# A change to a kernel

A Trainium2 kernel in raw Bass. Each change is traced through the code before it is run; then its result is given, and at the end why.

## The inputs

From the reference program:

~~~python
D_MODEL = 1024
BATCH = 1
SEQ = 512
DEPTH = 1
DEC_BATCH = 8
DEC_SEQ = 4
PAST_LEN = 256
PAGE_SIZE = 128
N_META = 16
EPS = 1e-6
D_FF = 2816
NH_M = 4
DH_M = D_MODEL // NH_M
D_M = NH_M * DH_M
CONV_W = 4
CHUNK_M = 64
NH_D = 8
DH_D = D_MODEL // (2 * NH_D)
DK_D = 2 * DH_D
DV_D = 2 * DH_D
D_D = NH_D * DV_D
ROT_DIM = DH_D // 4
ROPE_THETA = 500000.0
Q_BLOCK = 128
IN_WIDTHS = (D_M, D_M, NH_M, NH_M, NH_D * DK_D, NH_D * DK_D, D_D, D_MODEL, D_MODEL)
N_IN = sum(IN_WIDTHS)
kernel_name = "mlstm_diffattn_gated_hybrid_step"
~~~

The reference program's inputs, by name, type and shape:

~~~text
x_prompt: float32 [1, 512, 1024]
x_sample: float32 [8, 4, 1024]
cache_k: float32 [1, 20, 128, 8, 128]
cache_v: float32 [1, 20, 128, 8, 128]
page_table: int32 [8, 2]
state_C: float32 [1, 8, 4, 256, 256]
state_n: float32 [1, 8, 4, 256]
state_m: float32 [1, 8, 4]
state_conv: float32 [1, 8, 3, 1024]
meta_tokens: float32 [16, 1024]
ffn1_norm: float32 [1, 1024]
ffn1_w_gate: float32 [1, 1024, 2816]
ffn1_w_up: float32 [1, 1024, 2816]
ffn1_w_down: float32 [1, 2816, 1024]
mix_norm: float32 [1, 1024]
w_in: float32 [1, 1024, 7176]
conv_w: float32 [1, 4, 1024]
conv_b: float32 [1, 1024]
w_mq: float32 [1, 4, 256, 256]
w_mk: float32 [1, 4, 256, 256]
w_mv: float32 [1, 4, 256, 256]
b_igate: float32 [1, 4]
b_fgate: float32 [1, 4]
mlstm_norm: float32 [1, 4, 256]
lambda_q1: float32 [1, 64]
lambda_k1: float32 [1, 64]
lambda_q2: float32 [1, 64]
lambda_k2: float32 [1, 64]
subln: float32 [1, 128]
w_proj_a: float32 [1, 1024, 1024]
w_proj_b: float32 [1, 1024, 1024]
w_out: float32 [1, 1024, 1024]
ffn2_norm: float32 [1, 1024]
ffn2_w_gate: float32 [1, 1024, 2816]
ffn2_w_up: float32 [1, 1024, 2816]
ffn2_w_down: float32 [1, 2816, 1024]
final_norm: float32 [1024]
~~~

## The kernel

This version passes the check below. Parts that the changes do not touch are left out, as marked.

~~~python
from contextlib import ExitStack
import numpy as np
import concourse.bass as bass
from concourse import mybir
D = 1024
SEQ, NMETA, NB, DSEQ = 512, 16, 8, 4
PAST, PAGE = 256, 128
DFF = 2816
HM, DHM = 4, 256
HD, DHD = 8, 64
ROT, THETA = 16, 500000.0
EPS = 1e-6
LAMBDA_INIT = 0.2
NP_ = SEQ + NMETA
NS = NB * DSEQ
T = NP_ + NS
H2 = T // 2
DT = D // 128
FT = DFF // 128
KD = FT // 2
# ... lines 21 to 28 left out
EXT = 3 + NP_ + NB * 7
# ... lines 30 to 33 left out
C_BM = C_BLK + NS
C_SEL = C_BM + NB
# ... lines 36 to 39 left out
C_EPS = C_M1 + 1
C_N = C_EPS + 1
# ... lines 42 to 53 left out
    half = ROT // 2
# ... lines 55 to 81 left out
def build(nc, ins, outs, const_ap):
# ... lines 83 to 89 left out
    with ctx:
        cursor = [16512]
        def at(name, shape, dt, offset=None):
            size = int(np.prod(shape[1:])) * 4
            if offset is None:
                offset = cursor[0]
                cursor[0] += (size + 31) // 32 * 32
            return nc.alloc_sbuf_tensor_at(name, shape, dt, offset=offset)
# ... lines 98 to 100 left out
        slots = cursor[0]
# ... lines 102 to 104 left out
        slots_end = cursor[0]
        con = at("con", [128, C_N], f32)
        ones = at("ones", [128, 128], f32)
        gcol = at("gcol", [128, G_N], f32)
        tA = at("tA", [128, T], f32)
        tB = at("tB", [128, T], f32)
        rstd = at("rstd", [128, T], f32)
        small = at("small", [128, 64], f32)
        R = cursor[0]
# ... lines 114 to 123 left out
        TB4 = DT * T * 4
        RQ = R + EXT * DT * 4 + TB4
        E = at("E", [128, DT, EXT], f32, R)
        cc = at("cc", [128, DT, T], f32, R + EXT * DT * 4)
        qm = at("qm", [128, DT, T], f32, RQ)
# ... lines 129 to 131 left out
        RW = RV + 6 * D * 4
        rows = at("rows", [HM, 5, T], f32, RW)
# ... lines 134 to 139 left out
        gw = at("gw", [128, DT, 36], f32, RQ)
        gw_hi = at("gw_hi", [128, DT, 36], f32r, RQ + 1152)
        gw_lo = at("gw_lo", [128, DT, 36], f32r, RQ + 2304)
        sconv = at("sconv", [24, D], f32, RQ + 4096)
        cvt = at("cvt", [128, DT, 27], f32, slots + 24576)
        cvo = at("cvo", [27, D], f32, slots + 24576 + 1024)
        xs = at("xs", [128, DT, NS], f32, slots + 24576 + 1024 + 4096)
        Cb = at("Cb", [128, 4, 2, DHM], f32, slots)
        CT = at("CT", [128, 2, 2, DHM], f32, slots + 8192)
        kwb = at("kwb", [128, NB, DHM], f32, slots + 12288)
        nst = at("nst", [NB, HM, DHM], f32, slots + 20480)
        nrow = at("nrow", [NS, DHM], f32, slots + 24576)
        cpo = at("cpo", [128, 2, DHM], f32, slots + 25600)
        npo = at("npo", [1, D], f32, slots + 27648)
        assert slots + 27648 + 4096 <= slots_end
# ... lines 155 to 160 stand in the diff
               for i in range(3)]
        qz = at("qz", [128, 2, 2, T], f32, R + 2 * TB4 + 4 * NP_ * 4)
        assert (4 * NP_ + 4 * T) * 4 <= TB4
        Qbd = at("Qbd", [128, NB, HD, 64], f32, R + 2 * TB4)
# ... lines 165 to 169 left out
        KT = [[at(f"KT{b}{i}", [128, 4, PAST + NS], f32, o) for i, o in enumerate(where)] for b, where in
              enumerate(((slots + 24576, slots + 24576 + KT4), (R - 256 - 3 * T * 4, RW + 3328)))]
        assert slots + 24576 + 2 * KT4 <= slots_end and KT4 <= 3 * T * 4 and 3328 + KT4 <= 5 * T * 4
        o_hi = at("o_hi", [128, DT, T], f32r, R + TB4)
        o_lo = at("o_lo", [128, DT, T], f32r, R + 2 * TB4)
        m_hi = at("m_hi", [128, DT, T], f32r, R)
        m_lo = at("m_lo", [128, DT, T], f32r, RV)
        assert RW + 5 * T * 4 + 2048 + 64 <= REND, (RW + 5 * T * 4 + 2112, REND)
        assert R + 2 * FT * T * 4 <= REND
        ps = ctx.enter_context(nc.psum_tensor("ps", [128, 8, 512], f32))
# ... lines 180 to 185 left out
        gsub = small[:, 25:26]
# ... lines 187 to 201 left out
        def sem(name):
            return ctx.enter_context(nc.semaphore(name))
# ... lines 204 to 208 left out
        ring_full, ring_act, ring_dve = sem("ring_full"), sem("ring_act"), sem("ring_dve")
        evac = [sem(f"evac{s}") for s in range(2)]
        tile_hi, tile_lo, om_prod = sem("tile_hi"), sem("tile_lo"), sem("om_prod")
# ... lines 212 to 229 left out
        p_qkv = two_tiles("qkv", 3 * DT // 2, win, OFF_QKV)
# ... lines 231 to 244 left out
        def load(sp, p, j, s):
# ... lines 246 to 249 left out
            sp.dma_start(raw[s][:, 0:p.nk, :], panel(p.w[s], p.row[s], p.nk, col)).then_inc(loaded[s], 16)
# ... lines 251 to 254 left out
        def split_lo(v, p, j, s):
            v.wait_ge(hi_done[s], j + p.before)
            v.tensor_tensor(w_lo[s][:, 0:p.nk, :], raw[s][:, 0:p.nk, :],
                            w_hi[s][:, 0:p.nk, :].bitcast(f32), ALU.subtract).then_inc(lo_done[s], 1)
        def product(pe, p, j, s, bank, x_hi, x_lo, k0=0, first=True, last=True):
# ... lines 260 to 268 left out
        def two(bank):
            return ps[:, bank:bank + 2, 0:H2]
        def tok(t):
            return t.rearrange("p (b n) -> p b n", b=2)
        def dyn(t, j):
            return t[:, bass.ds(j, 1), :].rearrange("p o (b n) -> p (o b) n", b=2)
# ... lines 275 to 296 left out
        jobs, first_job = [], {}
# ... lines 298 to 308 left out
        def ring_done(eng, n):
            eng.wait_ge(ring_act if jobs[n] == "a" else ring_dve, jobs[:n + 1].count(jobs[n]))
# ... lines 311 to 313 left out
        def ring_wait(eng, n):
            eng.wait_ge(ring_full, n + 1)
            return ring_bank(n)
        def wide(bank, rows_, cols):
            return ps[0:rows_, bank:bank + 2, :].rearrange("p b n -> p (b n)")[:, 0:cols]
# ... lines 319 to 324 left out
        stored = sem("stored")
        st_state = [sem(f"st_state{i}") for i in range(4)]
        st_k = [sem(f"st_k{i}") for i in range(2)]
        st_c = sem("st_c")
        ones_ready, lam_row, lam_exp, lam_neg = sem("ones_ready"), sem("lam_row"), sem("lam_exp"), sem("lam_neg")
        sq_ready, sq_used, rstd_ready = sem("sq_ready"), sem("sq_used"), sem("rstd_ready")
        xt_ready, xhi_ready, xlo_done = sem("xt_ready"), sem("xhi_ready"), sem("xlo_done")
        gw_zero, ghi, glo, gates_full, gates_read = (sem("gw_zero"), sem("ghi"), sem("glo"), sem("gates_full"),
                                                     sem("gates_read"))
        xs_ready, cvt_ready, conv_ready, c_ready = sem("xs_ready"), sem("cvt_ready"), sem("conv_ready"), sem("c_ready")
        row_arg, row_fun, m_ready = sem("row_arg"), sem("row_fun"), sem("m_ready")
        qs_ready, kwb_ready = sem("qs_ready"), sem("kwb_ready")
# ... lines 337 to 343 stand in the diff
        rot_ready, qz_ready, s_full, max_ready, e_ready = (sem("rot_ready"), sem("qz_ready"), sem("s_full"),
                                                           sem("max_ready"), sem("e_ready"))
        a_ready, at_full, at_ready, o_full, o_ready = (sem("a_ready"), sem("at_full"), sem("at_ready"),
                                                       sem("o_full"), sem("o_ready"))
        qbd_ready, smax_ready, sp_ready = sem("qbd_ready"), sem("smax_ready"), sem("sp_ready")
        osq_ready, ofac_ready, on_ready, ohi_ready = sem("osq_ready"), sem("ofac_ready"), sem("on_ready"), sem("ohi_ready")
        t2 = [tA, tB]
# ... lines 351 to 353 left out
        def _(sp):
            xp = ins["x_prompt"][0]
            sp.dma_start(con[:, :], const_ap[:, 0:C_N]).then_inc(in_c, 16)
# ... lines 357 to 370 left out
            sp.dma_start(vecs[G_SUB:G_SUB + 1, :], ins["subln"]).then_inc(in_small, 16)
# ... lines 372 to 401 left out
            sp.dma_start(conv_prompt[0, 0], cvo[0:3, :]).then_inc(stored, 16)
            sp.dma_start(conv_sample[0].rearrange("b j d -> (b j) d"), cvo[3:27, :]).then_inc(stored, 16)
            sp.wait_ge(m_ready, 1)
            with nc.allow_non_contiguous_dma(reason="a few words"):
                sp.dma_start(m_prompt[0].rearrange("a h -> h a"), mout[:, 0:1]).then_inc(stored, 16)
                sp.dma_start(m_sample[0].rearrange("b h -> h b"), mout[:, 1:9]).then_inc(stored, 16)
            begin(sp, "states")
            sp.wait_ge(stored, 64)
# ... lines 410 to 424 left out
            sp.dma_start(n_sample[0], nst[:, :, :]).then_inc(stored, 16)
            for h in range(HM):
                sp.wait_ge(c_fin, h + 1)
                sp.dma_start(C_prompt[0, 0, h].rearrange("(v p) k -> p v k", p=128), cpo[:, :, :]).then_inc(st_c, 16)
            sp.wait_ge(n_fin, 1)
            sp.dma_start(n_prompt[0].rearrange("a h d -> a (h d)"), npo[:, :]).then_inc(stored, 16)
            for i in range(4):
                sp.wait_ge(st_state[i], 16 * len(pairs) // 4)
            sp.wait_ge(st_c, 16 * HM)
            sp.wait_ge(stored, 16 * 6)
# ... lines 435 to 440 left out
            for part in range(2):
                for i, (t0, n) in enumerate(BLOCKS):
                    ring_done(sp, first_job["rotary"] + 16 + 6 * part + i)
                    if part == 0:
                        dst = v_prompt[0, 0, t0:t0 + n] if i < 5 else v_sample[0].rearrange("b t h d -> (b t) h d")
                        sp.dma_start(dst.rearrange("t h d -> t (h d)"), vtok[0:n, i, :]).then_inc(stored, 16)
# ... lines 447 to 482 left out
            for t in range(5):
                ring_done(sp, first_job["last"] + t)
                if t == 0:
                    sp.dma_start(y_prompt[0, 0:96, :], xtok[16:112, 0, :]).then_inc(stored, 16)
                elif t < 4:
                    sp.dma_start(y_prompt[0, 112 * t - 16:112 * t + 96, :], xtok[:, t, :]).then_inc(stored, 16)
                else:
                    sp.dma_start(y_prompt[0, 432:512, :], xtok[0:80, 4, :]).then_inc(stored, 16)
# ... lines 491 to 493 left out
        def _(pe):
# ... lines 495 to 630 left out
            def state_q(n):
                h, b = pairs[n]
                pe.wait_ge(ct_ready, n + 1)
                for vt in range(2):
                    for kt in range(2):
                        c0 = NS * (2 * h + vt) + DSEQ * b
# ... lines 637 to 639 left out
            for n, (h, b) in enumerate(pairs):
# ... lines 641 to 643 left out
                for vt in range(2):
                    for kt in range(2):
                        c0 = kt * DHM + vt * 128
# ... lines 647 to 660 left out
            for half in range(2):
                mm = pe.matmul(ps[0:NB, 4 + half, :], con[0:NS, C_BM:C_BM + NB],
                               ktok[0:NS, 5, 512 * half:512 * half + 512], start=True, stop=True)
            mm.then_inc(nn_full, 1)
            for h in range(HM):
                if h >= 1:
                    pe.wait_ge(c_fin, h)
                for vt in range(2):
                    for blk in range(5):
                        nt = 128
                        mm = pe.matmul(ps[:, 7, DHM * vt:DHM * vt + DHM],
                                       vtok[0:nt, blk, DHM * h + 128 * vt:DHM * h + 128 * vt + 128],
                                       ktok[0:nt, blk, DHM * h:DHM * h + DHM], start=blk == 0, stop=blk == 4)
# ... lines 674 to 676 left out
                for blk in range(5):
                    nt = BLOCKS[blk][1]
                    mm = pe.matmul(ps[0:1, 4 + half, :], ones[0:nt, 0:1],
                                   ktok[0:nt, blk, 512 * half:512 * half + 512], start=blk == 0, stop=blk == 4)
# ... lines 681 to 697 stand in the diff
                        mm = pe.matmul(out, km[:, 2 * h + k, t0:t0 + nt], qm[:, 2 * h + k, q0:q0 + nq],
                                       start=k == 0, stop=k == 1)
                    return mm
                score(ps[:, 0, 0:SPLIT], 0, 0, SPLIT)
# ... lines 702 to 704 left out
                    nq = NP_ - t0 if blk < 5 else NS
                    pe.wait_ge(p_ready, 6 * h + max(blk - 1, 1))
                    score(ps[0:nt, (blk + 1) % 2, 0:nq], blk, t0, nq).then_inc(sc_full, 1)
                if h >= 1:
# ... lines 709 to 714 stand in the diff
                        if blk == 5:
                            out = ps[:, b + 1, NP_ - SPLIT:T - SPLIT]
                            pe.matmul(out, w, P6[0:nt, WOFF[5]:WOFF[5] + NS], start=False, stop=True,
                                      skip_group_check=True)
# ... lines 719 to 727 left out
                            pe.matmul(ps[:, b, t0:SPLIT], w, P6[0:nt, WOFF[blk]:WOFF[blk] + SPLIT - t0],
                                      start=blk == 0, stop=True, skip_group_check=True)
                        q0 = max(t0, SPLIT)
                        pe.matmul(ps[:, b + 1, q0 - SPLIT:NP_ - SPLIT], w,
# ... lines 732 to 737 stand in the diff
                        mm = pe.matmul(ps[:, half, 0:H2], ones[:, :], tC[:, o, half * H2:(half + 1) * H2],
                                       start=o == 0, stop=o == 1, skip_group_check=True)
                mm.then_inc(ssh_full, 1)
# ... lines 741 to 751 left out
            n = first_job["rotary"]
            for i in range(2 * DT):
                ring_free(pe, n)
                for half in range(2):
                    mm = pe.matmul(ps[:, ring_bank(n) + half, 0:H2], con[:, C_ROT:C_ROT + 128],
                                   qkv[:, i, half * H2:(half + 1) * H2], start=True, stop=True)
# ... lines 758 to 768 left out
            def scores(g):
# ... lines 770 to 779 left out
                for m in range(2):
# ... lines 781 to 788 left out
                    c0 = q0 if i < 4 else 248
# ... lines 790 to 911 left out
        def _(act):
            def copy(out, in_, scale=1.0):
                return act.activation(out, in_, ACT.Copy, scale=scale)
# ... lines 915 to 917 left out
            def norm(r, final=False):
                for i in range(DT):
                    if i >= 2:
                        act.wait_ge(sq_used, DT * r + i - 1)
                    act.activation(t2[i % 2][:, :], X[:, i, :], ACT.Square).then_inc(sq_ready, 1)
                act.wait_ge(sq_used, DT * (r + 1))
                act.activation(tok(rstd[:, :]), two(4), ACT.Ln, bias=con[:, C_EPS:C_EPS + 1],
                               scale=1.0 / D).then_inc(rstd_ready, 1)
                act.wait_ge(rstd_ready, 2 * r + 1)
                act.activation(rstd[:, :], rstd[:, :], ACT.Exp, scale=-0.5).then_inc(rstd_ready, 1)
                if not final:
                    for i in range(DT):
                        act.wait_ge(xt_ready, DT * r + i + 1)
                        copy(xn_hi[:, i, :], t2[i % 2][:, :]).then_inc(xhi_ready, 1)
            def gated(p, func, to_hi):
                act.activation(small[0:1, 60:61], con[0:1, 0:1], func)
                def body(j, q, jn):
# ... lines 935 to 937 left out
                    act.activation(tok(tA[:, :]), two(0), func).then_inc(evac[0], 1)
                    prepare(q, jn, 1)
                    if to_hi is not None:
                        act.wait_ge(evac[1], j + (p.ev0 + 1))
                        copy(dyn(to_hi, j), tok(tB[:, :])).then_inc(tile_hi, 1)
# ... lines 943 to 970 left out
            for i in range(DT):
                if jobs[i] == "a":
                    b = ring_wait(act, i)
                    copy(X[:, i, 0:448], ps[:, b, 0:448])
                    copy(X[:, i, 448:560], ps[:, b + 1, 0:112]).then_inc(ring_act, 1)
            act.wait_ge(lam_row, 1)
            act.activation(lam2[:, 0:2], lam2[:, 0:2], ACT.Exp).then_inc(lam_exp, 1)
# ... lines 978 to 992 left out
            copy(gw_hi[:, :, :], gw[:, :, :]).then_inc(ghi, 1)
            end(act, act_stage)
            begin(act, "xm")
            def xm_out(j):
# ... lines 997 to 999 left out
                copy(e[:, 3 + NP_:EXT].rearrange("p (b s) -> p b s", s=7)[:, :, 3:7],
                     ps[:, 1, NP_ - H2:H2].rearrange("p (b t) -> p b t", t=DSEQ)).then_inc(evac[0], 1)
# ... lines 1002 to 1006 left out
            act.activation(rows[:, 2, :], rows[:, 2, :], ACT.Exp).then_inc(row_fun, 1)
            act.wait_ge(row_fun, 1)
            act.activation(rows[:, 2, :], rows[:, 2, :], ACT.Ln, bias=1.0).then_inc(row_fun, 1)
            act.wait_ge(row_arg, 2)
            act.activation(rows[:, 0, :], rows[:, 0, :], ACT.Exp).then_inc(row_fun, 1)
            act.activation(wrow, wrow, ACT.Exp).then_inc(row_fun, 1)
            for m in range(1, 8):
                if jobs[n + m] == "a":
                    b = ring_wait(act, n + m)
                    nt = BLOCKS[m - 1][1] if m < 7 else 27
                    copy(vtok[0:nt, m - 1, :] if m < 7 else cvo[:, :], wide(b, nt, D)).then_inc(ring_act, 1)
            for h in range(HM + 1):
# ... lines 1019 to 1022 left out
                if h >= 1:
                    for i in (2 * h - 2, 2 * h - 1):
                        b = ring_wait(act, n + 9 + 2 * i)
                        copy(tok(qm[:, i, :]), two(b)).then_inc(ring_act, 1)
                        b = ring_wait(act, n + 10 + 2 * i)
                        copy(tok(km[:, i, :]), two(b), DHM ** -0.5).then_inc(ring_act, 1)
            end(act, act_stage)
            begin(act, "states")
            b = ring_wait(act, first_job["states"])
            copy(nT, ps[:, b, 0:64].rearrange("p (k s) -> p k s", k=2)).then_inc(ring_act, 1)
            for n in range(len(pairs)):
# ... lines 1034 to 1036 left out
                copy(CT[:, n % 2, :, :].rearrange("p a b -> p (a b)"), ps[:, n % 2, :]).then_inc(ct_ready, 1)
            act.wait_ge(iq_full, len(pairs))
            copy(inter.rearrange("p i s -> p (i s)"), ps[:, 6, 0:256])
            for h in range(HM):
                act.wait_ge(cf_full, h + 1)
                if h >= 1:
                    act.wait_ge(st_c, 16 * h)
# ... lines 1044 to 1068 stand in the diff
            begin(act, "om")
            def om_body(j, q, jn):
                for s in range(2):
                    prepare(q, jn, s)
                    act.wait_ge(mm_done[s], j + (p_om.before + 1))
                    act.wait_ge(tile_lo, j * 2 + (s + p_om.lo0))
                    act.activation(tok(t2[s][:, :]), two(2 * s), ACT.Sigmoid).then_inc(evac[s], 1)
                    act.wait_ge(om_prod, j * 2 + (s + 1))
                    copy(dyn(hm_hi, j * 2 + s), tok(t2[s][:, :])).then_inc(ohi_ready, 1)
# ... lines 1078 to 1082 left out
            plain(p_qkv, lambda j: copy(dyn(qkv, j * 2), two(0)).then_inc(evac[0], 1))
            end(act, act_stage)
            begin(act, "rotary")
            for m in range(12):
                n = first_job["rotary"] + 16 + m
                if jobs[n] == "a":
                    blk = m % 6
                    nt = BLOCKS[blk][1]
                    b = ring_wait(act, n)
                    if m >= 8:
                        act.wait_ge(st_k[blk % 2], 16 * (blk // 2))
                    copy(vtok[0:nt, blk, :] if m < 6 else kout[0:nt, blk % 2, :], wide(b, nt, D)).then_inc(ring_act, 1)
            end(act, act_stage)
            begin(act, "attend")
            for g in range(5 * HD + 3):
                if g < 5 * HD:
# ... lines 1099 to 1104 left out
                    for m in range(2):
# ... lines 1106 to 1109 left out
                        e = act.activation(dst, src, ACT.Exp, bias=rowmax[0:nq, c + m:c + m + 1],
                                           accum_out=rowsum[0:nq, c + m:c + m + 1])
                    e.then_inc(e_ready, 1)
                if 2 <= g < 5 * HD + 2:
                    at_copy(*divmod(g - 2, 5))
                if g >= 3 and (g - 3) % 5 == 4:
                    h = (g - 3) // 5
                    act.wait_ge(o_full, h + 1)
                    copy(qkv[:, h, 0:SPLIT], ps[:, 6, 0:SPLIT])
                    copy(qkv[:, h, SPLIT:NP_], ps[:, 7, 0:NP_ - SPLIT]).then_inc(o_ready, 1)
            end(act, act_stage)
            begin(act, "sample")
            for b in range(NB):
                n = score_job(b)
                for g in range(2):
                    bank = ring_wait(act, n + 2 * g)
                    copy(KT[b % 2][0][:, :, 128 * g:128 * g + 128],
                         ps[:, bank, :].rearrange("p (h n) -> p h n", h=4)).then_inc(ring_act, 1)
                act.wait_ge(smax_ready, b + 1)
                if b >= 2:
                    act.wait_ge(ring_full, value_job(b - 2) + 1)
                c = 3 * (b % 2)
                act.activation(Psm[:, b % 2, :], ps[0:64, ring_bank(n + 4), 0:PAST + NS], ACT.Exp,
# ... lines 1133 to 1154 stand in the diff
            begin(act, "b")
            gated(p_b, ACT.Sigmoid, m_hi)
            end(act, act_stage)
            begin(act, "out")
# ... lines 1159 to 1171 left out
            for t in range(5):
                n = first_job["last"] + t
                if jobs[n] == "a":
                    copy(xtok[:, t, :], wide(ring_wait(act, n), 112, D)).then_inc(ring_act, 1)
        @block.vector
        def _(v):
# ... lines 1178 to 1185 left out
            def norm(r, gain, hi0, final=False):
                v.wait_ge(rstd_ready, 2 * r + 2)
                def lo(i):
                    v.wait_ge(xhi_ready, hi0 + i + 1)
                    v.tensor_tensor(xn_lo[:, i, :], t2[i % 2][:, :], xn_hi[:, i, :].bitcast(f32),
                                    ALU.subtract).then_inc(xlo_done, 1)
                for i in range(DT):
# ... lines 1193 to 1195 left out
                    v.scalar_tensor_tensor(out, X[:, i, :], gcol[:, gain + i:gain + i + 1], rstd[:, :],
                                           ALU.mult, ALU.mult).then_inc(xt_ready, 1)
# ... lines 1198 to 1201 left out
            def up(p, lo_of):
                def body(j, q, jn):
# ... lines 1204 to 1207 left out
                    v.tensor_tensor(tok(tB[:, :]), two(2), tok(tA[:, :]), ALU.mult).then_inc(evac[1], 1)
                    prepare(q, jn, 1)
                    v.wait_ge(tile_hi, j + (p.hi0 + 1))
                    v.tensor_tensor(dyn(h_lo, j), tok(tB[:, :]), dyn(h_hi, j).bitcast(f32),
                                    ALU.subtract).then_inc(tile_lo, 1)
                loop(v, p, body)
            def down(p):
                def add(j, e):
                    v.wait_ge(mm_done[1], j * 2 + (e + p.before + 1))
                    v.scalar_tensor_tensor(dyn(X, j * 2 + e), two(2 * e), 0.5, dyn(X, j * 2 + e),
                                           ALU.mult, ALU.add).then_inc(evac[e], 1)
# ... lines 1219 to 1231 left out
            for i in range(DT):
                if jobs[i] == "d":
                    b = ring_wait(v, i)
# ... lines 1235 to 1242 left out
            v.scalar_tensor_tensor(lam2[:, 2:3], lam2[:, 1:2], LAMBDA_INIT, lam2[:, 0:1],
                                   ALU.subtract, ALU.subtract).then_inc(lam_neg, 1)
            b = ring_wait(v, DT)
# ... lines 1246 to 1248 left out
            v.scalar_tensor_tensor(mv, con[0:64, C_M1:C_M1 + 1], neglam[0:64, :], con[0:64, C_M0:C_M0 + 1],
                                   ALU.mult, ALU.add).then_inc(ring_dve, 1)
# ... lines 1251 to 1266 left out
            v.tensor_tensor(gw_lo[:, :, :], gw[:, :, :], gw_hi[:, :, :].bitcast(f32), ALU.subtract).then_inc(glo, 1)
# ... lines 1268 to 1270 left out
            def xm_body(j, q, jn):
# ... lines 1272 to 1277 left out
                v.tensor_copy(e[:, 3 + NP_:EXT].rearrange("p (b s) -> p b s", s=7)[:, :, 3:7],
                              ps[:, 3, NP_ - H2:H2].rearrange("p (b t) -> p b t", t=DSEQ)).then_inc(evac[1], 1)
# ... lines 1280 to 1285 left out
            v.tensor_scalar(tok(r[4]), ps[0:4, 4:6, 0:H2], bgate[:, 0:1], None, ALU.add).then_inc(gates_read, 1)
            v.tensor_copy(tok(r[0]), ps[32:36, 4:6, 0:H2]).then_inc(gates_read, 1)
            es = E[:, :, 3 + NP_:EXT].rearrange("p i (b s) -> p i b s", s=7)
            b = ring_wait(v, n)
# ... lines 1290 to 1299 left out
            v.scalar_tensor_tensor(r[2], r[1], 2.0, r[0], ALU.mult, ALU.subtract).then_inc(row_arg, 1)
# ... lines 1301 to 1318 left out
            v.tensor_tensor(sam(r[0]), sam(r[1]), sam(r[4])[:, :, DSEQ - 1:DSEQ].to_broadcast([HM, NB, DSEQ]),
                            ALU.subtract).then_inc(row_arg, 1)
            v.wait_ge(m_ready, 1)
            v.tensor_scalar(r[3], r[3], -1.0, None, ALU.mult)
            for i in range(DT):
# ... lines 1324 to 1335 left out
                if i == 3:
                    bank = ring_wait(v, n + 8)
# ... lines 1338 to 1342 left out
                    v.tensor_copy(small2[:, 80:208], ps[:, bank + 1, 0:128]).then_inc(ring_dve, 1)
            v.wait_ge(ring_full, n + 25)
            link(v.memset(ktok[:, 4, :], 0.0))
            for blk, (t0, nt) in enumerate(BLOCKS):
                bank = ring_wait(v, n + 25 + blk)
                v.tensor_tensor(ktok[0:nt, blk, :].rearrange("p (h d) -> p h d", h=HM),
                                wide(bank, nt, D).rearrange("p (h d) -> p h d", h=HM),
                                acol[0:nt, blk, 1, :].unsqueeze(2).to_broadcast([nt, HM, DHM]),
                                ALU.mult).then_inc(ring_dve, 1)
# ... lines 1352 to 1359 left out
            for h in range(HM):
                c = v.tensor_tensor(nqs[:, 2 * h:2 * h + 2, :].rearrange("p k (b t) -> p k b t", t=DSEQ),
                                    qs[:, 2 * h:2 * h + 2, :].rearrange("p k (b t) -> p k b t", t=DSEQ),
                                    nT.rearrange("p k (b h) -> p k b h", h=HM)[:, :, :, h:h + 1].to_broadcast([128, 2, NB, DSEQ]),
                                    ALU.mult)
            c.then_inc(qs_ready, 1)
            link(v.tensor_tensor(nst[:, :, :], nst[:, :, :], dec8.unsqueeze(2).to_broadcast([NB, HM, DHM]), ALU.mult))
            for n, (h, b) in enumerate(pairs):
                if b == 0:
                    if h >= 1:
                        v.wait_ge(cu_full, NB * h)
                    v.tensor_tensor(kwb[0:NS, :, :],
                                    ktok[0:NS, 5, DHM * h:DHM * h + DHM].unsqueeze(1).to_broadcast([NS, NB, DHM]),
                                    con[0:NS, C_BM:C_BM + NB].unsqueeze(2).to_broadcast([NS, NB, DHM]),
                                    ALU.mult).then_inc(kwb_ready, 1)
                v.wait_ge(cu_full, n + 1)
                st = Cb[:, n % 4, :, :].rearrange("p a b -> p (a b)")
                v.scalar_tensor_tensor(st, st, wbc[:, h, DSEQ * b + DSEQ - 1:DSEQ * b + DSEQ], ps[:, 2 + n % 2, :],
                                       ALU.mult, ALU.add).then_inc(c_new, 1)
            v.wait_ge(nn_full, 1)
            v.tensor_tensor(nst[:, :, :].rearrange("p h d -> p (h d)"), nst[:, :, :].rearrange("p h d -> p (h d)"),
                            wide(4, NB, D), ALU.add).then_inc(n_new, 1)
            v.wait_ge(nf_full, 1)
# ... lines 1383 to 1397 stand in the diff
                    d = P6[0:nt, WOFF[blk]:WOFF[blk] + nt]
                    c = v.tensor_tensor(d, d, mask, ALU.mult)
                link(c)
                for blk, (t0, nt) in enumerate(BLOCKS):
                    nq_ = NP_ - t0 if blk < 5 else NS
                    v.wait_ge(sc_full, 6 * h + blk + 1)
                    if blk == 0:
                        v.tensor_tensor(P6[:, 0:SPLIT], ps[:, 0, 0:SPLIT], P6[:, 0:SPLIT], ALU.mult)
                        v.tensor_tensor(P6[:, SPLIT:NP_], ps[:, 1, 0:NP_ - SPLIT], P6[:, SPLIT:NP_],
                                        ALU.mult).then_inc(p_ready, 1)
                    else:
# ... lines 1409 to 1415 stand in the diff
                link(c)
                for half, (c0, c1) in enumerate(((0, SPLIT), (SPLIT, T))):
# ... lines 1418 to 1432 stand in the diff
            end(v, dve_stage)
            begin(v, "om")
            def om_body(j, q, jn):
# ... lines 1436 to 1442 stand in the diff
            loop(v, p_om, om_body)
            end(v, dve_stage)
            begin(v, "a_qkv")
            def a_body(j, q, jn):
# ... lines 1447 to 1449 left out
                v.tensor_tensor(dyn(M, j), two(2), tok(tA[:, :]), ALU.mult).then_inc(evac[1], 1)
# ... lines 1451 to 1453 left out
            def qkv_body(j, q, jn):
# ... lines 1455 to 1457 left out
                v.tensor_copy(dyn(qkv, j * 2 + 1), two(2)).then_inc(evac[1], 1)
# ... lines 1459 to 1463 left out
            for i in range(2 * DT):
                bank = ring_wait(v, first_job["rotary"] + i)
                v.tensor_tensor(tok(t2[i % 2][:, :]), two(bank), tok(sin), ALU.mult).then_inc(ring_dve, 1)
                link(v.tensor_tensor(qkv[:, i, :], qkv[:, i, :], cos, ALU.mult))
                v.tensor_tensor(qkv[:, i, :], qkv[:, i, :], t2[i % 2][:, :], ALU.add).then_inc(rot_ready, 1)
            for m in range(12):
                n = first_job["rotary"] + 16 + m
                if jobs[n] == "d":
                    blk = m % 6
                    nt = BLOCKS[blk][1]
                    bank = ring_wait(v, n)
                    if m >= 8:
                        v.wait_ge(st_k[blk % 2], 16 * (blk // 2))
                    v.tensor_copy(vtok[0:nt, blk, :] if m < 6 else kout[0:nt, blk % 2, :], wide(bank, nt, D)).then_inc(ring_dve, 1)
# ... lines 1478 to 1482 left out
            def scaled_q(h):
# ... lines 1484 to 1486 left out
                v.tensor_scalar(qz[64:128, h % 2, 1, 0:NP_], qkv[64:128, h, 0:NP_], DHD ** -0.5, None,
                                ALU.mult).then_inc(qz_ready, 1)
            def combine(g):
# ... lines 1490 to 1497 left out
                v.scalar_tensor_tensor(Pat[g % 3][0:nq_, 0, 0:nk], Pat[g % 3][0:nq_, 1, 0:nk], rinv[0:nq_, c + 1:c + 2],
                                       Pat[g % 3][0:nq_, 0, 0:nk], ALU.mult, ALU.add).then_inc(a_ready, 1)
# ... lines 1500 to 1529 left out
            for b in range(NB + 1):
                if b >= 1:
                    c = 3 * ((b - 1) % 2)
                    ring_done(v, score_job(b - 1) + 4)
                    link(v.reciprocal(srm[:, c + 2:c + 3], srm[:, c + 1:c + 2]))
                    v.tensor_scalar(Psm[:, (b - 1) % 2, :], Psm[:, (b - 1) % 2, :], srm[:, c + 2:c + 3], mv, ALU.mult,
                                    ALU.mult).then_inc(sp_ready, 1)
                if b < NB:
                    n = score_job(b)
                    for g in range(2):
                        bank = ring_wait(v, n + 2 * g + 1)
                        v.tensor_copy(KT[b % 2][1][:, :, 128 * g:128 * g + 128],
                                      ps[:, bank, :].rearrange("p (h n) -> p h n", h=4)).then_inc(ring_dve, 1)
                    bank = ring_wait(v, n + 4)
                    c = 3 * (b % 2)
                    v.reduce_max(srm[:, c:c + 1], ps[0:64, bank, 0:PAST + NS], AX.X, negate=True).then_inc(smax_ready, 1)
                if b >= 1:
                    n = value_job(b - 1)
                    bank = ring_wait(v, n)
                    v.tensor_copy(AT3[:, (b - 1) % 2, 0:2, :], ps[:, bank, 0:64].rearrange("p (g s) -> p g s", g=2))
                    v.tensor_copy(AT3[0:NS, (b - 1) % 2, 2, :], ps[0:NS, bank, 64:96]).then_inc(ring_dve, 1)
                    bank = ring_wait(v, n + 1)
                    v.tensor_copy(qkv[:, 0:DT, NP_ + 4 * b - 4:NP_ + 4 * b],
# ... lines 1553 to 1563 stand in the diff
            begin(v, "b")
            def b_body(j, q, jn):
                prepare(q, jn, 0)
                v.wait_ge(evac[0], j + (p_b.ev0 + 1))
                v.wait_ge(mm_done[1], j + (p_b.before + 1))
                v.wait_ge(tile_lo, j * 2 + p_b.lo0)
                v.tensor_tensor(tok(tB[:, :]), two(2), tok(tA[:, :]), ALU.mult).then_inc(tile_lo, 1)
                v.wait_ge(tile_lo, j * 2 + (p_b.lo0 + 1))
                v.tensor_tensor(tok(tB[:, :]), tok(tB[:, :]), dyn(M, j), ALU.add).then_inc(evac[1], 1)
                prepare(q, jn, 1)
                v.wait_ge(tile_hi, j + (p_b.hi0 + 1))
                v.tensor_tensor(dyn(m_lo, j), tok(tB[:, :]), dyn(m_hi, j).bitcast(f32),
                                ALU.subtract).then_inc(tile_lo, 1)
# ... lines 1577 to 1579 left out
            def wo_body(j, q, jn):
                for s in range(2):
                    prepare(q, jn, s)
                    v.wait_ge(mm_done[s], j + (p_wo.before + 1))
                    v.tensor_tensor(dyn(X, j * 2 + s), two(2 * s), dyn(X, j * 2 + s), ALU.add).then_inc(evac[s], 1)
# ... lines 1585 to 1597 left out
            for t in range(5):
                n = first_job["last"] + t
                if jobs[n] == "d":
                    v.tensor_copy(xtok[:, t, :], wide(ring_wait(v, n), 112, D)).then_inc(ring_dve, 1)
# ... lines 1602 to 1623 left out
~~~

## The check

Each version is built for the chip and then run in the instruction-level simulator with its race detector on. The run must end, and the outputs must be finite and agree with the reference within bounds. A version can fail by a data race, a semaphore race, a deadlock, NaN or inf, wrong values, a read of memory that it has not written, or a refusal by the build. The simulator fills memory that was never written with NaN and refuses most reads of bytes that still belong to an earlier tile.

## Change 1, to the kernel above

~~~diff
--- before.py
+++ after.py
@@ -155,6 +155,11 @@
         hm_hi = at("hm_hi", [128, DT, T], f32r, R)
         hm_lo = at("hm_lo", [128, DT, T], f32r, R + TB4)
         M = at("M", [128, DT, T], f32, RQ + TB4)
+        u4 = at("u4", [128, HM, T], f32, slots + 24576)
+        fac4 = at("fac4", [128, HM, T], f32, RQ + TB4)
+        assert slots + 24576 + HM * T * 4 <= slots_end
+        ofac = at("ofac", [128, HD, T], f32, slots + 2 * KD * 512)
+        assert slots + 2 * KD * 512 + HD * T * 4 <= slots_end
         qkv = at("qkv", [128, 3 * DT, T], f32, R)
         assert R + 3 * TB4 <= RQ + TB4
         Pat = [at(f"Pat{i}", [128, 2, NP_], f32, R + 2 * TB4 + 2 * NP_ * 4 * i if i < 2 else slots + 24576)
@@ -337,7 +342,8 @@
         ct_full, ct_ready, cu_full, c_new, iq_full = sem("ct_full"), sem("ct_ready"), sem("cu_full"), sem("c_new"), sem("iq_full")
         nn_full, n_new, nf_full, n_fin, cf_full, c_fin = (sem("nn_full"), sem("n_new"), sem("nf_full"), sem("n_fin"),
                                                           sem("cf_full"), sem("c_fin"))
-        bc_full, bc_ready, wt_ready, we_ready = sem("bc_full"), sem("bc_ready"), sem("wt_ready"), sem("we_ready")
+        bM_full, bM_ready, bm_full, bm_ready = sem("bM_full"), sem("bM_ready"), sem("bm_full"), sem("bm_ready")
+        wt_ready, we_ready, om_gated = sem("wt_ready"), sem("we_ready"), sem("om_gated")
         sc_full, p_ready, num_full, sqh_ready = sem("sc_full"), sem("p_ready"), sem("num_full"), sem("sqh_ready")
         ssh_full, u_ready, ln_ready, fac_ready, hm_ready = (sem("ssh_full"), sem("u_ready"), sem("ln_ready"),
                                                             sem("fac_ready"), sem("hm_ready"))
@@ -681,17 +687,19 @@
             mm.then_inc(nf_full, 1)
             end(pe, pe_stage)
             begin(pe, "heads")
+            def spread(h, row):
+                for half in range(2):
+                    mm = pe.matmul(ps[:, half, 0:H2], con[0:HM, C_SEL + 128 * h:C_SEL + 128 * h + 128],
+                                   rows[:, row, half * H2:(half + 1) * H2], start=True, stop=True)
+                return mm
             for h in range(HM):
-                if h >= 1:
+                if h == 0:
+                    spread(0, 2).then_inc(bM_full, 1)
+                    pe.wait_ge(bM_ready, 1)
+                else:
                     pe.wait_ge(u_ready, h)
-                for w in range(2):
-                    if w == 1:
-                        pe.wait_ge(bc_ready, 2 * h + 1)
-                    for half in range(2):
-                        mm = pe.matmul(ps[:, half, 0:H2], con[0:HM, C_SEL + 128 * h:C_SEL + 128 * h + 128],
-                                       rows[:, 2 + w, half * H2:(half + 1) * H2], start=True, stop=True)
-                    mm.then_inc(bc_full, 1)
-                pe.wait_ge(bc_ready, 2 * h + 2)
+                spread(h, 3).then_inc(bm_full, 1)
+                pe.wait_ge(bm_ready, h + 1)
                 def score(out, blk, q0, nq):
                     t0, nt = BLOCKS[blk]
                     for k in range(2):
@@ -709,6 +717,8 @@
                     pe.wait_ge(hm_ready, h)
                 for blk, (t0, nt) in enumerate(BLOCKS):
                     pe.wait_ge(p_ready, 6 * h + blk + 1)
+                    if blk == 5 and h + 1 < HM:
+                        spread(h + 1, 2).then_inc(bM_full, 1)
                     for o in range(3):
                         w = vtok[0:nt, blk, DHM * h + 128 * o:DHM * h + 128 * o + 128] if o < 2 else ones[0:nt, :]
                         b = 2 + 2 * o
@@ -732,6 +742,8 @@
                                   P6[0:nt, WOFF[blk] + q0 - t0:WOFF[blk] + NP_ - t0],
                                   start=blk == 0, stop=True, skip_group_check=True)
                 mm.then_inc(num_full, 1)
+                if h + 1 < HM:
+                    pe.wait_ge(bM_ready, h + 2)
                 for o in range(2):
                     pe.wait_ge(sqh_ready, 2 * h + o + 1)
                     for half in range(2):
@@ -1044,25 +1056,26 @@
                 copy(cpo[:, :, :].rearrange("p a b -> p (a b)"), ps[:, 7, :]).then_inc(c_fin, 1)
             end(act, act_stage)
             begin(act, "heads")
+            act.wait_ge(bM_full, 1)
+            copy(tok(tA[:, :]), two(0)).then_inc(bM_ready, 1)
             for h in range(HM):
-                act.wait_ge(bc_full, 2 * h + 1)
-                if h >= 1:
-                    act.wait_ge(hm_ready, h)
-                copy(tok(tA[:, :]), two(0)).then_inc(bc_ready, 1)
-                act.wait_ge(bc_full, 2 * h + 2)
-                act.activation(tok(rstd[:, :]), two(0), ACT.Exp).then_inc(bc_ready, 1)
+                act.wait_ge(bm_full, h + 1)
+                act.activation(tok(rstd[:, :]), two(0), ACT.Exp).then_inc(bm_ready, 1)
                 act.wait_ge(wt_ready, h + 1)
                 act.activation(P6[:, 0:WOFF[4]], P6[:, 0:WOFF[4]], ACT.Exp)
                 act.activation(P6[0:16, WOFF[4]:WOFF[5]], P6[0:16, WOFF[4]:WOFF[5]], ACT.Exp)
                 act.activation(P6[0:NS, WOFF[5]:], P6[0:NS, WOFF[5]:], ACT.Exp).then_inc(we_ready, 1)
+                if h + 1 < HM:
+                    act.wait_ge(bM_full, h + 2)
+                    copy(tok(tA[:, :]), two(0)).then_inc(bM_ready, 1)
                 act.wait_ge(num_full, h + 1)
                 for o in range(2):
                     act.activation(tC[:, o, 0:SPLIT], ps[:, 2 + 2 * o, 0:SPLIT], ACT.Square)
                     act.activation(tC[:, o, SPLIT:T], ps[:, 3 + 2 * o, 0:T - SPLIT], ACT.Square).then_inc(sqh_ready, 1)
-                act.wait_ge(u_ready, h + 1)
-                act.activation(rstd[:, :], rstd[:, :], ACT.Ln).then_inc(ln_ready, 1)
-                act.wait_ge(ln_ready, h + 1)
-                act.activation(rstd[:, :], rstd[:, :], ACT.Exp, scale=-0.5).then_inc(fac_ready, 1)
+            act.wait_ge(u_ready, HM)
+            act.activation(u4[:, :, :], u4[:, :, :], ACT.Ln).then_inc(ln_ready, 1)
+            act.wait_ge(ln_ready, 1)
+            act.activation(fac4[:, :, :], u4[:, :, :], ACT.Exp, scale=-0.5).then_inc(fac_ready, 1)
             for s in range(2):
                 split_hi(act, p_om, 0, s)
             end(act, act_stage)
@@ -1133,22 +1146,23 @@
                                bias=srm[:, c:c + 1], accum_out=srm[:, c + 1:c + 2]).then_inc(ring_act, 1)
             end(act, act_stage)
             begin(act, "subln")
-            for h in range(HD + 1):
-                if h < HD:
+            for half in range(2):
+                for h in range(4 * half, 4 * half + 4):
                     if h >= 2:
                         act.wait_ge(ring_full, first_job["subln"] + h - 1)
                     act.activation(t2[h % 2][:, :], qkv[:, h, :], ACT.Square).then_inc(osq_ready, 1)
+                for h in range(4 * half, 4 * half + 4):
+                    bank = ring_wait(act, first_job["subln"] + h)
+                    act.activation(tok(ofac[:, h, :]), two(bank), ACT.Ln, bias=con[:, C_EPS:C_EPS + 1],
+                                   scale=1.0 / 128).then_inc(ring_act, 1)
+            for h in range(HD):
+                ring_done(act, first_job["subln"] + h)
+                act.activation(ofac[:, h, :], ofac[:, h, :], ACT.Exp, scale=-0.5).then_inc(ofac_ready, 1)
                 if h >= 1:
-                    m = h - 1
-                    bank = ring_wait(act, first_job["subln"] + m)
-                    if m >= 1:
-                        act.wait_ge(on_ready, m)
-                    act.activation(tok(rstd[:, :]), two(bank), ACT.Ln, bias=con[:, C_EPS:C_EPS + 1],
-                                   scale=1.0 / 128).then_inc(ring_act, 1)
-                    ring_done(act, first_job["subln"] + m)
-                    act.activation(rstd[:, :], rstd[:, :], ACT.Exp, scale=-0.5).then_inc(ofac_ready, 1)
-                    act.wait_ge(on_ready, m + 1)
-                    copy(o_hi[:, m, :], qkv[:, m, :]).then_inc(xhi_ready, 1)
+                    act.wait_ge(on_ready, h)
+                    copy(o_hi[:, h - 1, :], qkv[:, h - 1, :]).then_inc(xhi_ready, 1)
+            act.wait_ge(on_ready, HD)
+            copy(o_hi[:, HD - 1, :], qkv[:, HD - 1, :]).then_inc(xhi_ready, 1)
             for s in range(2):
                 split_hi(act, p_b, 0, s)
             end(act, act_stage)
@@ -1383,15 +1397,15 @@
             v.tensor_copy(npo[:, :], wide(4, 1, D)).then_inc(n_fin, 1)
             end(v, dve_stage)
             begin(v, "heads")
-            for h in range(HM):
-                v.wait_ge(bc_ready, 2 * h + 1)
-                if h >= 1:
-                    v.wait_ge(num_full, h)
+            def weight_arg(h):
+                v.wait_ge(bM_ready, h + 1)
                 for blk, (t0, nt) in enumerate(BLOCKS):
                     nq_ = NP_ - t0 if blk < 5 else NS
                     c = v.tensor_scalar(P6[0:nt, WOFF[blk]:WOFF[blk] + nq_], tA[0:nt, t0:t0 + nq_],
                                         acol[0:nt, blk, 0, h:h + 1], 0.0, ALU.add, ALU.min)
                 c.then_inc(wt_ready, 1)
+            weight_arg(0)
+            for h in range(HM):
                 v.wait_ge(we_ready, h + 1)
                 for blk, (t0, nt) in enumerate(BLOCKS):
                     mask = con[0:nt, C_CAUSAL:C_CAUSAL + nt] if blk < 5 else con[0:NS, C_BLK:C_BLK + NS]
@@ -1409,7 +1423,9 @@
                         p = P6[0:nt, WOFF[blk]:WOFF[blk] + nq_]
                         v.tensor_tensor(p, ps[0:nt, (blk + 1) % 2, 0:nq_], p, ALU.mult).then_inc(p_ready, 1)
                 v.wait_ge(num_full, h + 1)
-                v.wait_ge(bc_ready, 2 * h + 2)
+                if h + 1 < HM:
+                    weight_arg(h + 1)
+                v.wait_ge(bm_ready, h + 1)
                 for half, (c0, c1) in enumerate(((0, SPLIT), (SPLIT, T))):
                     c = v.scalar_tensor_tensor(rstd[:, c0:c1], ps[:, 6 + half, 0:c1 - c0], -1.0, rstd[:, c0:c1],
                                                ALU.mult, ALU.max)
@@ -1418,15 +1434,15 @@
                     c = v.tensor_tensor(rstd[:, c0:c1], ps[:, 6 + half, 0:c1 - c0], rstd[:, c0:c1], ALU.max)
                 link(c)
                 link(v.scalar_tensor_tensor(rstd[:, :], rstd[:, :], EPS, rstd[:, :], ALU.mult, ALU.mult))
-                v.wait_ge(ssh_full, h + 1)
-                v.scalar_tensor_tensor(tok(rstd[:, :]), two(0), 1.0 / DHM, tok(rstd[:, :]),
-                                       ALU.mult, ALU.add).then_inc(u_ready, 1)
-                v.wait_ge(fac_ready, h + 1)
                 for o in range(2):
+                    v.wait_ge(sqh_ready, 2 * h + o + 1)
                     g = gcol[:, G_ML + 2 * h + o:G_ML + 2 * h + o + 1]
                     for half, (c0, c1) in enumerate(((0, SPLIT), (SPLIT, T))):
-                        c = v.scalar_tensor_tensor(qm[:, 2 * h + o, c0:c1], ps[:, 2 + 2 * o + half, 0:c1 - c0], g,
-                                                   rstd[:, c0:c1], ALU.mult, ALU.mult)
+                        c = v.tensor_scalar(qm[:, 2 * h + o, c0:c1], ps[:, 2 + 2 * o + half, 0:c1 - c0], g, None, ALU.mult)
+                    if o == 0:
+                        v.wait_ge(ssh_full, h + 1)
+                        v.scalar_tensor_tensor(tok(u4[:, h, :]), two(0), 1.0 / DHM, tok(rstd[:, :]),
+                                               ALU.mult, ALU.add).then_inc(u_ready, 1)
                 c.then_inc(hm_ready, 1)
             for s in range(2):
                 split_lo(v, p_om, 0, s)
@@ -1436,7 +1452,9 @@
                 for s in range(2):
                     prepare(q, jn, s)
                     v.wait_ge(evac[s], j + (p_om.ev0 + 1))
-                    v.tensor_tensor(tok(t2[s][:, :]), tok(t2[s][:, :]), dyn(qm, j * 2 + s), ALU.mult).then_inc(om_prod, 1)
+                    v.tensor_tensor(tok(t2[s][:, :]), tok(t2[s][:, :]), dyn(qm, j * 2 + s), ALU.mult).then_inc(om_gated, 1)
+                    v.wait_ge(om_gated, j * 2 + (s + 1))
+                    v.tensor_tensor(tok(t2[s][:, :]), tok(t2[s][:, :]), dyn(fac4, j), ALU.mult).then_inc(om_prod, 1)
                     v.wait_ge(ohi_ready, j * 2 + (s + 1))
                     v.tensor_tensor(dyn(hm_lo, j * 2 + s), tok(t2[s][:, :]), dyn(hm_hi, j * 2 + s).bitcast(f32),
                                     ALU.subtract).then_inc(tile_lo, 1)
@@ -1553,11 +1571,14 @@
                                   ps[:, bank, 0:32].rearrange("p (h t) -> p h t", t=DSEQ)).then_inc(ring_dve, 1)
             end(v, dve_stage)
             begin(v, "subln")
-            for m in range(HD):
-                v.wait_ge(ofac_ready, m + 1)
-                v.scalar_tensor_tensor(qkv[:, m, :], qkv[:, m, :], gsub, rstd[:, :], ALU.mult, ALU.mult).then_inc(on_ready, 1)
-                v.wait_ge(xhi_ready, 2 * DT + m + 1)
-                v.tensor_tensor(o_lo[:, m, :], qkv[:, m, :], o_hi[:, m, :].bitcast(f32), ALU.subtract)
+            for h in range(HD + 1):
+                if h < HD:
+                    v.wait_ge(ofac_ready, h + 1)
+                    v.scalar_tensor_tensor(qkv[:, h, :], qkv[:, h, :], gsub, ofac[:, h, :], ALU.mult,
+                                           ALU.mult).then_inc(on_ready, 1)
+                if h >= 1:
+                    v.wait_ge(xhi_ready, 2 * DT + h)
+                    v.tensor_tensor(o_lo[:, h - 1, :], qkv[:, h - 1, :], o_hi[:, h - 1, :].bitcast(f32), ALU.subtract)
             for s in range(2):
                 split_lo(v, p_b, 0, s)
             end(v, dve_stage)
~~~

### Trace

1. The hunks, in order.
   - Allocation: `u4` at slots+24576, `fac4` at RQ+TB4, `ofac` at slots+11264.
   - Semaphores: `bc_*` gives way to `bM_*`, `bm_*`; `om_gated` is new.
   - PE heads: `spread` writes banks 0-1; the row-2 spread for h+1 moves to blk 5, and a `bM_ready` wait precedes the square sums.
   - ACT heads: the `tA` copy runs a head ahead; Ln and Exp run once over `u4`.
   - ACT subln: all Ln into `ofac`, then all Exp.
   - DVE heads: `weight_arg(h+1)` follows `num_full`; `qm` gets the ungated product and `u4` the argument.
   - DVE om: an extra multiply by `fac4`. DVE subln: skewed loop.

2. Space. T=560, KD=11, TB4=17920. `u4` and `fac4` take 4*560*4=8960 bytes; `u4` ends at slots+33536. `KT` in the passing code ends at 24576+2*4608=33792 under the same `slots_end` assert, so `u4` fits. `ofac` takes 17920 and ends at slots+29184. These are aliases and add no total.

3. Heads, h=0. PE: `spread(0, 2)` gives bM_full=1; ACT copies to `tA`, bM_ready=1; PE spreads row 3, bm_full=1; ACT writes `rstd`, bm_ready=1; scores start. DVE `weight_arg(0)` waits for bM_ready 1 and gives wt_ready=1. ACT exponentiates P6, we_ready=1, then waits for bM_full 2. Can that block? PE reaches blk 5 on p_ready 6, which DVE gives from we_ready and sc_full alone. It closes: bM_full becomes 2 with no help from ACT past we_ready.

4. Do banks 0-1 collide there? `p_ready` 6h+6 means DVE has read every score bank. ACT then copies banks 0-1 while PE writes banks 3, 5 and 7. The square-sum matmuls return to 0-1 only after `pe.wait_ge(bM_ready, h + 2)`. Row 3 for h+1 waits for `u_ready` h+1, after DVE has read the sums. No two engines meet in a bank.

5. Is `tA` overwritten early? ACT's copy for h+1 follows `act.wait_ge(wt_ready, h + 1)`, so DVE has finished reading it. P6: `weight_arg(h+1)` runs after `num_full` h+1, when PE has finished with P6. Middle trip h=2: DVE waits for bM_ready 4, made from bM_full 4 issued in PE's h=2 blk 5. Last trip h=3: all three `h + 1 < HM` tests skip, and the totals are 4 each.

6. Removed waits. ACT once waited for `u_ready` before reusing `tC`. Now it waits for `num_full` h+1. PE issues the h-1 square sums before those matmuls, and the Trainium skill's TensorE page states that MATMULs start and complete in program order; the reads are done. `rstd`: ACT's next write needs bm_full h+2, behind u_ready h+1, which follows DVE's read. That closes it too.

7. Banks 2-5: DVE reads 2-3 only after sqh_ready 2h+1 while ACT squares 4-5; then it waits for 2h+2. Next-head numerators wait for `hm_ready`, after both engines have read. `qm[:, 2h+o]` is overwritten after num_full, so its scores are complete; other heads use other rows. `tensor_scalar(..., g, None, ALU.mult)` has the form used in `scaled_q`.

8. `fac4` occupies M's place. M is first written in a_qkv, after om. ACT writes `fac4` after u_ready 4, when every score and numerator has finished. The om reader sees it because `evac[s]` comes from ACT after that Exp. `dyn(fac4, j)` has j=0..3, one head per pair `j*2+s`. Algebra: sigmoid times (num*g) times fac, the old product regrouped. `om_gated` reaches 2j+s+1 before the second multiply, and `ohi_ready` still follows `om_prod`.

9. `u4` at slots+24576 overlaps `cpo` (25600-27648) and `npo` (27648-31744). Are the last stores from those finished before DVE writes `u4[:, 0]` (24576-26816) and `u4[:, 1]` (to 29056)? `sp` waits for `st_c` 64 and `stored` 96 at the end of its states part. ACT itself waits for only 48 of `st_c`. Whether DVE's `begin(v, "heads")` takes an order from those waits lies in left-out lines. In the printed heads code no `sp` increment reaches DVE before `u4`. This is open, and no fault follows from the printed lines alone.

10. `u4` against the om weight splits. If raw, w_hi, w_lo stand in that order, w_hi ends at slots+22528, clear of `u4`, and w_lo overlaps it. DVE's `split_lo` waits on `hi_done`, which ACT gives after reading `u4`; ACT is strict FIFO per the Trainium skill's PSUM page. The count `j + p.before` looks one short for j=0, but the same wait must already order the read of `w_hi[s]`; the increments are left out, so the offset cannot be settled from print.

11. Subln. Half 0: squares h=0..3; h=2 waits for the first matmul, h=3 for the second. Then Ln 0..3. Half 1: h=4 waits for matmul 2, already seen; h=7 for matmul 5. Even a ring of two pairs proceeds, as Ln 0-3 has freed them. Then Exp h follows its own Ln through `ring_done`.

12. Exp and normalise: ACT h=1 gives ofac_ready=2, waits for on_ready 1, which DVE gives from ofac_ready 1. DVE h=1 gives on_ready=2, then waits for xhi 2*DT+1, which ACT's copy supplies. The last trip waits for xhi 2*DT+8, met by ACT's copy after the loop. No cycle. `ofac` overlaps `KT[0][0]`, whose PE reads precede PE's subln matmuls in order; ACT writes after `ring_wait`. ACT's split into w_hi follows `on_ready` HD, so DVE is done with `ofac`.

13. Weighing. Every new handshake counts out, banks stay apart, and the algebra holds. The riskiest access is the `u4` write over `cpo` and `npo`; the printed `sp.wait_ge(st_c, 16 * HM)` and `stored` waits finish those stores on `sp`, but the link to DVE is unseen. A data race there is the main alternative; a pass is the more likely forecast.

Verdict before the run: it passes the check (chance of passing: 60 in 100).

### Result

The version failed with a data race.

~~~text
RaceCondition: Single-core race (core 0)
WRITE(u4_103) without proper synchronization with prior op READ(cpo_98) that updates st_c to 64, but this WRITE only waited on st_c >= 48. The prior op is SDMA packets on HWDGE queue of SP (qSPDynamicHW) engines 0,1,2,3,4,5,6,7,8,9,10,11,12,13,14,15 (#172 on engine 0).
Prior Instruction I-373 :  SP DMACopy wait:S[c_fin]>=4 out=[dt.float32@out_4_set+196608:[[256, 128], [32768, 2], [1, 256]]] in=[dt.float32@cpo_98_set:[[512, 128], [256, 2], [1, 256]]] queue=qSPDynamicHW mode=Copy oob_is_err=True cce_op=AluOpType.bypass single_packet=False ant_dge_precooked=True  update:S[st_c]+=16
Current Instruction I-8285 : DVE TensorScalarPtr wait:S[ssh_full]>=1 out=[dt.float32@u4_103_set:[[2240, 128], [1, 560]]] in=[dt.float32@ps_set:[[4096, 128], [512, 2], [1, 280]], 0.00390625, dt.float32@rstd_63_set:[[560, 128], [1, 560]]] op0=AluOpType.mult reverse0=False op1=AluOpType.add reverse1=False apply_transpose=False is_tensor_scalar_addr=False is_scalar_tensor_tensor=True is_tensor_tensor_scan=False negate_second_output=False  update:S[u_ready]++1
~~~

## Trying a fix

Step 9 left this open: `I-8285`, the DVE write of `u4`, knows `st_c` only to 48, while `I-373` still reads `cpo` and brings it to 64. `npo` overlaps too, under `stored` 96. DVE has to wait for both before its first `u4` write.

~~~diff
--- before.py
+++ after.py
@@ -1406,4 +1406,6 @@
                 c.then_inc(wt_ready, 1)
             weight_arg(0)
+            v.wait_ge(st_c, 16 * HM)
+            v.wait_ge(stored, 16 * 6)
             for h in range(HM):
                 v.wait_ge(we_ready, h + 1)
~~~

The two counts are those that `sp` already awaits at the end of its states part, so they cover the last `cpo` store and the `npo` store. Their producers, `c_fin` and `n_fin`, precede heads, so no cycle forms. Later `stored` increments follow the wait of `sp` for 96. The remaining risk is a second race hidden behind this one, around `ofac` or `fac4`, whose older occupants are partly in left-out lines. Chance of passing: 77 in 100.

The patched version passed the check.

The pass confirms that the two waits close the reported race and that no second fault or deadlock was behind them; it was not run on a chip. The patch cures the fault and keeps the whole change. It gives up an overlap: the stores must end before DVE masks the first head's weights, though no write needs them until the `u4` writes in the `if o == 0:` branch. The try asks for both before the first `u4` write, but that write ends at slots+26816, over `cpo` only, and needs the `st_c` wait alone. The `stored` wait is first needed by the write of `u4[:, 1]`, which reaches `npo` at slots+27648. No run tested the `stored` wait alone.

## Why change 1 failed

The rule that decides the case comes from the message: an engine's write must be ordered after an earlier DMA's read of the same bytes, here, as the message puts it, by that DMA's full increment, `st_c` 64. A wait for less does not stand in for it, even when it reaches the writer through another engine. Before the change the argument stayed in `rstd`, which lies outside the slots, so this write touched no byte that a store still read.

The Trainium skill's DMA page says only the full count shows that a DMA's data has landed, and its overview calls unsynchronised access a real hazard. A chip could therefore put `u4` bytes into `C_prompt`; the long work before the write makes it unlikely in practice (not run).

The trace in hindsight. Step 9 went wrong, after finding both the overlap and the count: "ACT itself waits for only 48 of `st_c`". It then called the matter open because `begin(v, "heads")` might carry an order, and step 13 turned that into a pass. The waits it named on `sp` hold up SP's own queue only. No printed wait on either semaphore stands on DVE, and no printed increment from SP reaches DVE between those waits and `u4`, so a race was the likelier finding on the printed lines.

The second exposure in the same step, `npo`, is also covered in the patched version, by the `stored` wait. In step 10 the doubt about `j + p.before` is not borne out: `split_lo` stands unchanged in a passing kernel. Step 5 counts three `h + 1 < HM` tests where the diff has four (two on PE, one each on ACT and DVE); all four skip at h=3, so its conclusion stands. The other sizes and handshake counts recount correctly.

To carry over. When a new buffer is placed over a staging buffer that a DMA stores from, compare the last store's full semaphore count with the largest count that the new writer's engine has waited on, directly or through another engine. A wait on the queue that issued the store orders only that queue until it signals the writer.
